# A change to a kernel

A Trainium2 kernel in raw Bass. Each change is traced through the code before it is run; then its result is given, and at the end why.

## The inputs

From the reference program:

~~~python
D_MODEL = 1024
BATCH = 1
SEQ = 256
DEPTH = 2
PLE_DIM = 256
SC_WIDTH = 512
SC_CONV = 3
GLA_HEADS = 4
GLA_DK = 64
GLA_DV = 128
GLA_GATE_RANK = 16
GLA_TAU = 16.0
GLA_CHUNK = 64
MLA_HEADS = 4
MLA_NOPE = 128
MLA_ROPE = 64
MLA_V = 128
MLA_Q_RANK = 256
MLA_KV_RANK = 128
ROPE_THETA = 10000.0
Q_BLOCK = 128
N_GROUPS = 8
EXPERTS_PER_GROUP = 8
N_EXPERTS = N_GROUPS * EXPERTS_PER_GROUP
TOP_K = 2
EXPERT_HIDDEN = 256
MOE_BLOCK = 128
DN_ALPHA = (2 * DEPTH) ** 0.25
DN_BETA = (8 * DEPTH) ** -0.25
LN_EPS = 1e-5
RMS_EPS = 1e-6
GLA_QK = GLA_HEADS * GLA_DK
GLA_VW = GLA_HEADS * GLA_DV
MLA_QK = MLA_NOPE + MLA_ROPE
MLA_VW = MLA_HEADS * MLA_V
IN_SPLIT_SIZES = (SC_WIDTH, SC_WIDTH, SC_WIDTH,
                  GLA_QK, GLA_QK, GLA_VW, GLA_GATE_RANK, GLA_VW,
                  MLA_Q_RANK, MLA_KV_RANK, MLA_ROPE,
                  D_MODEL, D_MODEL, D_MODEL)
BR_WIDTH = SC_WIDTH + GLA_VW + MLA_VW
kernel_name = "hybrid_conv_gla_mla_hmoe_deepnorm"
~~~

The reference program's inputs, by name, type and shape:

~~~text
x: float32 [1, 256, 1024]
p: float32 [2, 1, 256, 256]
positions: int32 [1, 256]
ln0_g: float32 [1024]
ln0_b: float32 [1024]
w_in: float32 [2, 1024, 6608]
w_conv: float32 [2, 3, 512]
w_gla_gate: float32 [2, 16, 256]
b_gla_gate: float32 [2, 256]
gla_norm_g: float32 [2, 128]
mla_q_norm_g: float32 [2, 256]
mla_kv_norm_g: float32 [2, 128]
w_uq: float32 [2, 256, 768]
w_ukv: float32 [2, 128, 1024]
w_br: float32 [2, 1536, 1024]
w_o: float32 [2, 1024, 1024]
ln1_g: float32 [2, 1024]
ln1_b: float32 [2, 1024]
w_grp: float32 [2, 1024, 8]
b_grp: float32 [2, 8]
w_exp: float32 [2, 1024, 8, 8]
b_exp: float32 [2, 8, 8]
w_gate: float32 [2, 64, 1024, 256]
w_up: float32 [2, 64, 1024, 256]
w_down: float32 [2, 64, 256, 1024]
ln2_g: float32 [2, 1024]
ln2_b: float32 [2, 1024]
w_ple_gate: float32 [2, 1024, 1024]
b_ple_gate: float32 [2, 1024]
w_ple_up: float32 [2, 256, 1024]
ln3_g: float32 [2, 1024]
ln3_b: float32 [2, 1024]
~~~

## The kernel

This version passes the check below. Parts that the changes do not touch are left out, as marked.

~~~python
from contextlib import ExitStack
import numpy as np
import concourse.bass as bass
from concourse import mybir
F32 = mybir.dt.float32
I32 = mybir.dt.int32
U32 = mybir.dt.uint32
ALU = mybir.AluOpType
ACT = mybir.ActivationFunctionType
AX = mybir.AxisListType
D, SEQ, DEPTH, PLE = 1024, 256, 2, 256
T, K = SEQ // 128, D // 128
SC, GH, DK, DV, LR, CH = 512, 4, 64, 128, 16, 64
TAU = 16.0
MH, NOPE, ROPE, MV, QR, KVR = 4, 128, 64, 128, 256, 128
# ... lines 16 to 22 left out
C_V = C_QK + 2 * GH * DK
C_LR = C_V + GH * DV
C_R = C_LR + LR
C_LAT = C_R + GH * DV
# ... lines 27 to 34 left out
JOBS = ["xT0_lo", "xT0_hi", "xT1_lo", "xT1_hi", "lat", "grP", "gqk", "vecT", "glr", "z", "latT", "krT", "gvQ",
        "gvR", "qn", "qr", "kn", "vv", "ktT", "ab", "qrT", "AT", "sc0", "kv0", "kv2", "sc1", "cxP", "cxQ", "pT0", "pT1",
        "glao", "uT", "yc", "none", "none"]
# ... lines 38 to 67 left out
    runs, n = [], 0
# ... lines 69 to 89 left out
        runs = [split_runs(gate[i] + up[i] + down[i]) for i in range(2)]
# ... lines 91 to 119 left out
PLAN = plan()
# ... lines 121 to 123 left out
PAIRS = (MID - 2) // 2
def build(nc, a):
    ctx = ExitStack()
    with ctx:
        def sb(name, shape, dt=F32):
            return ctx.enter_context(nc.sbuf_tensor(name, shape, dt))
        def sem(name):
            return ctx.enter_context(nc.semaphore(name))
        ring = sb("ring", [128, RING, SLOT])
        x = sb("x", [128, T, D])
        xT = sb("xT", [128, K, SEQ])
        ident = sb("ident", [128, 128])
        gmask = sb("gmask", [128, 128], I32)
        smask = sb("smask", [128, 128])
        tri = sb("tri", [128, 128])
        ones = sb("ones", [128, 128])
        iota = sb("iota", [128, NE])
        iota32m = sb("iota32m", [128, 7])
        cos = sb("cos", [128, T, ROPE // 2])
# ... lines 143 to 149 stand in the diff
        gnorm = mats[:, 128:256]
        wr = mats[:, 256:832].rearrange("p (k n) -> p k n", k=K)
        br = mats[:, 832:904]
        wgg = mats[:, 1032:1288]
        vec = mats[0:65, 904:1032]
        vecT = sb("vecT", [128, 65])
        lnT = sb("lnT", [128, 16])
        st = sb("st", [128, 64])
        minus_half = sb("minus_half", [128, 8])
        st6 = sb("st6", [128, T, 2, 6])
        mv = sb("mv", [128, T, 2])
        rstd = sb("rstd", [128, T])
        NS = 19592
        S = sb("scratch", [128, NS])
        used = [0]
        def area(n):
            o = used[0]
            used[0] += n
            assert used[0] <= NS, used[0]
# ... lines 169 to 187 left out
        ke = v2(oM + 3584, 2, SEQ)
# ... lines 189 to 193 left out
        vg = v2(area(1024), T, 512)
        rs = v2(area(1024), T, GH, DV)
        oSt = area(1536)
        St = v2(oSt, 3, 2, 256)
# ... lines 198 to 201 left out
        pT0 = v2(oL, MH, SEQ)
        pT1 = v2(oL + 1024, MH, 128)
        vm = v2(area(1024), T, 512)
        oKr = area(512)
        krT = v2(oKr, 2, SEQ)
        qrT = v2(area(512), 2, SEQ)
        oS = area(1536)
        sc0 = v2(oS, MH, 128)
        sc1 = v2(oS + 512, MH, SEQ)
        qr = v2(oS, T, MH, ROPE)
        rope_tmp = [v2(oS + 512 + 256 * i, T, MH, ROPE // 2) for i in range(4)]
# ... lines 213 to 220 left out
        qnT = v2(oQ, MH, SEQ)
        ycT = v2(oQ, MH, SEQ)
        oK = area(1024)
        knT = v2(oK, MH, SEQ)
        ybT = v2(oK, GH, SEQ)
# ... lines 226 to 246 left out
        x1T = [xT[:, :, 0:128], pads[:, 0:1024].rearrange("p (k n) -> p k n", k=K)]
# ... lines 248 to 259 left out
        xgT = pads[:, 0:1024].rearrange("p (k n) -> p k n", k=K)
        ysb = mats[:, 0:1024]
        silu = pads[:, 1024:1280]
        hperm = pads[:, 1280:1536].rearrange("p (c n) -> p c n", c=2)
        hT = pads[:, 1536:1792].rearrange("p (c n) -> p c n", c=2)
        PwT = pads[:, 1792:2048]
        Psel = [pads[:, 2048 + 256 * i:2304 + 256 * i].rearrange("p (t n) -> p t n", t=T) for i in range(2)]
        lg = pads[:, 1024:1168].rearrange("p (t n) -> p t n", t=T)
        rt = pads[:, 1168:1296].rearrange("p (t n) -> p t n", t=T)
        asg = pads[:, 1296:1424].rearrange("p (t n) -> p t n", t=T)
        alpha_ident = pads[:, 1424:1552]
        big = [pads[:, 1024 * i:1024 * i + 1024].rearrange("p (a b) -> p a b", a=OVER) for i in range(2)]
# ... lines 272 to 277 left out
        ps = ctx.enter_context(nc.psum_tensor("ps", [128, 8, 512], F32))
# ... lines 279 to 317 left out
        ht_full, ht_ready = sem("ht_full"), sem("ht_ready")
        y_low, y_full, y_ready, y_high = sem("y_low_full"), sem("y_full"), sem("y_ready"), sem("y_high")
        combined, last_parts = sem("combined"), sem("last_down_third_quarter")
        last_quarter, low_combined = sem("last_down_quarter"), sem("low_combined")
        out_done = sem("out_done")
        last_half, out_half = sem("last_half"), sem("out_half")
        last_low = sem("last_product_low")
        passed = sem("waits_passed")
        power_in, power_out = sem("power_in"), sem("power_out")
        eps_added, mixed = sem("eps_added"), sem("mixed")
        first_rank, second_logits, first_P = sem("first_rank"), sem("second_logits"), sem("first_P")
        gathered_low = sem("gathered_low")
        weights_ready = sem("weights_ready")
        def bank(p, i=0):
            return 2 * (p % 4) + i
        def job(name):
            n = JOBS.index(name)
            return n % 4, len([j for j in JOBS[n % 4:n:4] if j != "none"])
        def pair(name):
            p = job(name)[0]
# ... lines 338 to 343 stand in the diff
        def wait_free(eng, name, L):
            p, i = job(name)
            eng.wait_ge(free[p], L * JOBS_OF[p] + (i + 1))
        def wait_read(eng, name, L):
            p, i = job(name)
            eng.wait_ge(free[p], L * JOBS_OF[p] + (i + 2))
        def unit_pos(name):
            return UNITS.index(name) if name in UNITS else TAIL0 + TAIL.index(name)
        def slot_ap(i):
            if i < RING:
                return ring[:, i, :]
            if i == XSLOT:
                return x.rearrange("p t d -> p (t d)")
            o = slot0 + SLOT * (i - RING)
            return S[:, o:o + SLOT]
        def run_ap(slots):
            step = slots[1] - slots[0] if len(slots) > 1 else 1
            if slots[0] < RING:
                return ring[:, slots[0]:slots[-1] + 1:step, :]
            if slots[0] == XSLOT:
                return slot_ap(XSLOT).unsqueeze(1)
# ... lines 365 to 401 left out
        def _(sp):
            def issue(q, L, src, dst):
                wait_slot(q, L)
                sp.dma_start(dst, src).then_inc(landed[PLAN[L]["slots"][q]], 16)
# ... lines 406 to 425 left out
            def rows_unit(q, L, w, r0, nk, c0, nc_):
                dst = slot_ap(PLAN[L]["slots"][q])[:, 0:nk * nc_].rearrange("p (k n) -> p k n", k=nk)
                issue(q, L, w_rows(w, L, r0, nk, c0, nc_), dst)
            def small_loads(L):
# ... lines 430 to 436 left out
                sp.dma_start(gnorm[:, :], a["gla_norm_g"][L:L + 1, :].to_broadcast([128, DV])).then_inc(small, 16)
# ... lines 438 to 443 left out
                sp.dma_start(br[:, 0:NG], a["b_grp"][L:L + 1, :].to_broadcast([128, NG])).then_inc(small, 16)
                sp.dma_start(br[:, NG:NLG], a["b_exp"][L:L + 1, :].to_broadcast([128, NE])).then_inc(small, 16)
# ... lines 446 to 450 left out
            for L in range(DEPTH):
                for q, name in enumerate(UNITS):
                    if q == 4:
                        if L == 0:
                            sp.dma_start(slot_ap(PLAN[0]["carried"]), a["ln0"].rearrange("g d -> (g d)").unsqueeze(0)
                                         .to_broadcast([128, 2 * D])).then_inc(landed[PLAN[0]["carried"]], 16)
# ... lines 457 to 461 left out
                    elif name == "uq":
                        rows_unit(q, L, a["w_uq"], 0, 2, 0, MH * (NOPE + ROPE))
                    elif name == "ukv":
                        rows_unit(q, L, a["w_ukv"], 0, 1, 0, MH * (NOPE + MV))
# ... lines 466 to 472 left out
                    elif name == "ln1":
                        issue(q, L, a["ln1"][L:L + 1, :, :].rearrange("l g d -> l (g d)")
                              .to_broadcast([128, 2 * D]), slot_ap(PLAN[L]["slots"][q]))
                def load(s, n, count, experts, arrived, step=None, skipped=0):
# ... lines 477 to 483 left out
                    src = w[bass.ds(experts[n % 4], count), :, :]
                    src = src.rearrange("e (p k) n -> p e (k n)", k=K if n < 8 else 2)
                    sp.dma_start(run_ap(PLAN[L]["slots"][q:q + count]), src).then_inc(arrived[leader_of(L, s, n)], 16)
# ... lines 487 to 534 left out
                for c, o, size in ((0, 0, D), (1, 0, 512), (1, 512, 512)):
                    for n in range(4):
# ... lines 537 to 539 left out
                        src = a["w_down"][e:e + 1, :, :].rearrange("e (p c) n -> p c (e n)", c=2)
                        sp.dma_start(slot_ap(slot)[:, D * c + o:D * c + o + size], src[:, c, o:o + size]).then_inc(
                            landed[leader_of(L, ALLG - 1, 8 + n)] if c == 0 else (last_quarter if o else last_parts), 16)
                for i, name in enumerate(TAIL):
                    q = TAIL0 + i
                    if name in ("ln2", "ln3"):
                        issue(q, L, a[name][L:L + 1, :, :].rearrange("l g d -> l (g d)")
                              .to_broadcast([128, 2 * D]), slot_ap(PLAN[L]["slots"][q]))
# ... lines 548 to 553 left out
                    elif name == "bple":
                        issue(q, L, a["b_ple_gate"][L:L + 1, :].to_broadcast([128, D]),
# ... lines 556 to 563 left out
        def _(pool):
# ... lines 565 to 572 left out
            pool.memset(ident[:, :], 0.0).then_inc(pool_chain, 1)
            pool.wait_ge(pool_chain, 1)
            pool.affine_select(out=ident[:, :], in_=ident[:, :], compare_op=ALU.not_equal, fill=1.0, base=0,
# ... lines 576 to 581 left out
            pool.memset(smask[:, :], 0.0)
# ... lines 583 to 594 left out
            c(pool.memset(pads[:, :], 0.0))
            pool.affine_select(out=gmask_f[:, :], in_=gmask_f[:, :], compare_op=ALU.is_ge, fill=0.0, base=0,
                               pattern=[[1, 128]], channel_multiplier=-1)
            pool.affine_select(out=smask[:, :], in_=smask[:, :], compare_op=ALU.is_ge, fill=-1e30, base=0,
# ... lines 599 to 606 left out
            for L in range(DEPTH):
# ... lines 608 to 611 left out
                for i in range(3):
                    for t in range(T):
                        rsqrt_of_norm(L, f"ln{i + 1}", t, 6 * L + 2 * i + t + 3)
                    if i == 1 and L + 1 < DEPTH:
                        for t in range(T):
                            wait_full(pool, f"acc{t}", L)
                        pool.memset(pads[:, :], 0.0).then_inc(pads_zero, 1)
        @block.tensor
        def _(pe):
            mm = pe.matmul
            def start_job(name, L):
                wait_free(pe, name, L)
            def end_job(name, ins):
                ins.then_inc(full[job(name)[0]], 1)
            def fm(name, units, L, nk=K, rhs=None, release=True):
# ... lines 627 to 632 left out
                for m in range(4):
                    for k in range(nk):
                        ins = mm(out[:, m * SEQ:m * SEQ + SEQ], w[k // per][:, k % per, m * 128:m * 128 + 128],
# ... lines 636 to 641 left out
            def tm_tile(name, units, L, ncols, t):
# ... lines 643 to 645 left out
                for k in range(K):
# ... lines 647 to 649 left out
                    ins = mm(half(name, t)[:, 0:ncols], xT[:, k, 128 * t:128 * t + 128], w[k // 4][:, k % 4, :],
# ... lines 651 to 666 left out
            def product(out, lhsT, rhs, more=False, signal=None):
                last = lhsT.shape[1] - 1
                for k in range(last + 1):
                    ins = mm(out, lhsT[:, k, :], rhs[:, k, :], start=(k == 0 and not more), stop=(k == last),
                             skip_group_check=True)
# ... lines 672 to 680 left out
            def keep_clock(out, n):
                for _ in range(n):
                    mm(out, ident[:, :], ident[:, :].unsqueeze(1).to_broadcast([128, out.shape[1], 128]), start=True, stop=True)
            def transposes_of_x(prefix, rnd, L, t):
                for n, part in enumerate(("lo", "hi")):
# ... lines 686 to 689 left out
                    for kk in range(4):
                        k = 4 * n + kk
                        ins = pe.transpose(half(name, 0)[:, kk * 128:kk * 128 + 128],
                                           x[:, t, k * 128:k * 128 + 128], ident[:, :])
# ... lines 694 to 699 left out
            def tm_quarter(name, unit_names, lhsT, L, t, n, between=None):
                start_job(name, L)
                for k in range(K):
# ... lines 703 to 706 left out
                    ins = mm(half(name, 0), lhsT[:, k, 128 * t:128 * t + 128], w[:, k % 4, :],
# ... lines 708 to 714 left out
            keep_clock(ps[:, 7, :].rearrange("p (a n) -> p a n", a=4), IDLE["first LayerNorm"])
            pe.wait_ge(pre_vec, 16)
            pe.transpose(ps[:, 6, 0:16], ln0rows, ident[0:16, 0:16]).then_inc(ln0_full, 1)
            keep_clock(ps[:, 7, :].rearrange("p (a n) -> p a n", a=4), IDLE["first x"])
            transposes_of_x("xT", 0, 0, 0)
            pe.wait_ge(lnT_ready, 1)
            keep_clock(ps[:, 7, :].rearrange("p (a n) -> p a n", a=4), IDLE["first xT"])
            for L in range(DEPTH):
# ... lines 723 to 740 left out
                end_job("vecT", pe.transpose(pair("vecT")[:, 0:65], vec[:, :], ident[0:65, 0:65]))
                start_job("glr", L)
                wl = wlr.rearrange("p k n -> p (k n)")
                for k in range(K):
                    j, n = k % 4, (LR if k == K - 1 else 32)
                    ins = mm(pair("glr")[32 * j:32 * j + n, 0:SEQ], wl[:, LR * k:LR * k + n], xT[:, k, :],
# ... lines 747 to 751 left out
                start_job("krT", L)
                for i in range(2):
                    for t in range(T):
                        o = i * SEQ + t * 128
                        ins = pe.transpose(pair("krT")[:, o:o + 128], krp[:, t, i, :], ident[:, :])
                end_job("krT", ins)
                wait_read(pe, "glr", L)
                start_job("z", L)
                for i in range(2):
                    ins = mm(pair("z")[:, i * SEQ:i * SEQ + SEQ], wgg[:, i * 128:i * 128 + 128], glrT,
# ... lines 762 to 766 left out
                for i in range(3):
                    for t in range(T):
                        o = i * SEQ + t * 128
                        ins = pe.transpose(pair("latT")[:, o:o + 128], lat[:, t, i * 128:i * 128 + 128], ident[:, :])
# ... lines 771 to 787 left out
                wuq = unit("uq", L)[:, 0:2 * MH * (NOPE + ROPE)].rearrange("p (k h n) -> p k h n", k=2, h=MH)
                first = True
                for h in range(MH):
                    for k in range(2):
                        ins = mm(pair("qn")[:, h * SEQ:h * SEQ + SEQ], wuq[:, k, h, 0:NOPE], cqT[:, k, :],
# ... lines 793 to 798 left out
                for t in range(T):
                    for k in range(2):
                        ins = mm(half("qr", t)[:, 0:MH * ROPE], cqT[:, k, 128 * t:128 * t + 128],
# ... lines 802 to 804 left out
                wukv = unit("ukv", L)[:, 0:MH * (NOPE + MV)].rearrange("p (h n) -> p h n", h=MH)
                start_job("kn", L)
                for h in range(MH):
                    ins = mm(pair("kn")[:, h * SEQ:h * SEQ + SEQ], wukv[:, h, 0:NOPE], ckvT, start=True, stop=True)
                end_job("kn", ins)
                start_job("vv", L)
                for t in range(T):
                    ins = mm(half("vv", t), ckvT[:, 128 * t:128 * t + 128], wukv[:, :, NOPE:NOPE + MV],
# ... lines 813 to 815 left out
                once(pe, "ktF_ready", L)
                start_job("ktT", L)
                for t in range(T):
                    for i in range(2):
                        o = (t * 2 + i) * 128
                        ins = pe.transpose(pair("ktT")[:, o:o + 128], ktF[:, i, 128 * t:128 * t + 128], ident[:, :])
                        if t == 0 and i == 0:
                            flush(ins)
                once(pe, "router_sums_ready", L)
                end_job("ktT", mm(half("ktT", 1)[:, 0:2 * NLG], ones[:, :], router_sums, start=True, stop=True))
                fm("ab", ("ab0", "ab1"), L, rhs=xT)
                once(pe, "qr_ready", L)
                start_job("qrT", L)
                for i in range(2):
                    for t in range(T):
                        o = i * SEQ + t * 128
                        ins = pe.transpose(pair("qrT")[:, o:o + 128],
                                           qr[:, t, 2 * i:2 * i + 2, :].rearrange("p h n -> p (h n)"), ident[:, :])
                        if i == 0 and t == 0:
                            flush(ins)
                end_job("qrT", ins)
                once(pe, "gla_in_ready", L)
# ... lines 838 to 855 stand in the diff
                scores("sc0", 0, 128)
                wait_read(pe, "ktT", L)
                once(pe, "vg_ready", L)
                def increments(name, chunks):
                    start_job(name, L)
                    for c in chunks:
                        p0, t = 64 * (c % 2), c // 2
                        for i in range(2):
                            ins = mm(half(name, c % 2)[:, i * 256:i * 256 + 256], kt[p0:p0 + 64, t, i, :],
                                     vg[p0:p0 + 64, t, i * 256:i * 256 + 256], start=True, stop=True)
                    end_job(name, ins)
                increments("kv0", (0, 1))
                increments("kv2", (2,))
                scores("sc1", 1, SEQ)
                c0, c1 = quarters("ac", L)
                x0, x1 = quarters("ax", L)
                wait_unit(pe, "ac0", L)
                start_job("cxP", L)
                product(half("cxP", 0), x11, c0, False, cx_full)
                once(pe, "xs_cx_ready", L)
                once(pe, "ws_cx_ready", L)
                start_job("cxQ", L)
                product(half("cxQ", 0), xs_cx[0], blocks(t1_cx), False, cx_full)
                product(half("cxQ", 1), xs_cx[2], x0, False, cx_full)
                wait_unit(pe, "ac1", L)
                pe.wait_ge(cx_read, 3 * L + 1)
                product(half("cxP", 0), x12, c1, True, cx_full)
                once(pe, "t2_cx_ready", L)
                end_job("cxP", product(half("cxP", 1), xs_cx[1], c0))
                pe.wait_ge(cx_read, 3 * L + 2)
                product(half("cxQ", 0), xs_cx[3], x1, True, cx_full)
                once(pe, "t4_cx_ready", L)
                pe_release(1)
                pe.wait_ge(cx_read, 3 * L + 3)
                end_job("cxQ", product(half("cxQ", 1), x22, c1, True))
                pe_release(3)
                once(pe, "soft0_ready", L)
# ... lines 893 to 921 stand in the diff
                for i in range(4):
                    for t in range(T):
                        o = i * SEQ + t * 128
                        ins = pe.transpose(pair("uT")[:, o:o + 128], cx[:, t, 128 * i:128 * i + 128], ident[:, :])
                end_job("uT", ins)
                wait_read(pe, "pT0", L)
                wait_read(pe, "pT1", L)
                wait_read(pe, "vv", L)
                start_job("yc", L)
                for h in range(MH):
                    o = h * SEQ
                    ins = mm(pair("yc")[:, o:o + SEQ], vm[:, 0, h * 128:h * 128 + 128], pT0[:, h, :],
                             start=True, stop=True, skip_group_check=True)
                    if h == 0:
                        flush(ins)
                    ins = mm(pair("yc")[:, o + 128:o + 256], vm[:, 1, h * 128:h * 128 + 128], pT1[:, h, :],
                             start=False, stop=True, skip_group_check=True)
                end_job("yc", ins)
                def yb_transposes():
                    wait_read(pe, "glao", L)
                    start_job("ybT", L)
                    for h in range(GH):
                        for t in range(T):
                            o = h * SEQ + t * 128
                            ins = pe.transpose(pair("ybT")[:, o:o + 128], rs[:, t, h, :], ident[:, :])
# ... lines 947 to 1013 left out
                def merged_transposes(t, n):
# ... lines 1015 to 1017 left out
                    for kk in range(4):
                        k = 4 * n + kk
                        ins = pe.transpose(half(name, 0)[:, kk * 128:kk * 128 + 128],
                                           merged[:, t, k * 128:k * 128 + 128], ident[:, :])
# ... lines 1022 to 1040 left out
                def mixed_transposes(t, n):
# ... lines 1042 to 1044 left out
                    for kk in range(4):
                        k = 4 * n + kk
                        ins = pe.transpose(half(name, 0)[:, kk * 128:kk * 128 + 128],
                                           x[:, t, k * 128:k * 128 + 128], ident[:, :])
# ... lines 1049 to 1051 left out
                def logits(t, n):
# ... lines 1053 to 1056 left out
                    for k in range(4 * n, 4 * n + 4):
                        ins = mm(out[:, 0:NLG], x1T[t][:, k, :], wr[:, k, :], start=(k == 0), stop=(k == K - 1))
# ... lines 1059 to 1064 left out
                def rank_of_first_tile():
# ... lines 1066 to 1068 left out
                    mm(r[:, 0:NE], tri[:, :], asg[:, 0, :], start=True, stop=True, skip_group_check=True)
                    mm(r[:, NE:3 * NE], ones[:, :], asg[:, 0, :].unsqueeze(1).to_broadcast([128, 2, NE]),
                       start=False, stop=False, skip_group_check=True).then_inc(first_rank, 1)
# ... lines 1072 to 1080 left out
                def begin_acc(t):
# ... lines 1082 to 1084 left out
                    for n in range(2):
# ... lines 1086 to 1092 left out
                        ins = mm(half(f"acc{t}", n), alpha_ident, x[:, t, 512 * n:512 * n + 512],
                                 start=True, stop=True, skip_group_check=True)
# ... lines 1095 to 1102 left out
                def gather_of_first_tile():
# ... lines 1104 to 1106 left out
                    for k in range(K):
                        mm(ps[:, k // 4, (k % 4) * 128:(k % 4) * 128 + 128], xT[:, k, 0:128], Psel[0][:, 0, :],
                           start=(k % 4 == 0), stop=False, skip_group_check=True)
                def gather_of_second_tile(c):
                    pe.wait_ge(P_ready, c)
                    once(pe, "xp_ready", L)
                    for k in range(K):
                        if k == 4:
                            once(pe, "xp_high_ready", L)
                        ins = mm(ps[:, k // 4, (k % 4) * 128:(k % 4) * 128 + 128], xT[:, k, 128:256], Psel[0][:, 1, :],
                                 start=False, stop=True, skip_group_check=True)
# ... lines 1118 to 1121 left out
                keep_clock(ps[:, 7, :].rearrange("p (a n) -> p a n", a=4), IDLE["router"])
                once(pe, "asg_ready", L)
                r = half("rank", 0)
                mm(r[:, NE:2 * NE], tri[:, :], asg[:, 1, :], start=False, stop=True, skip_group_check=True)
                end_job("rank", mm(r[:, 2 * NE:3 * NE], ones[:, :], asg[:, 1, :], start=False, stop=True,
                                   skip_group_check=True))
# ... lines 1128 to 1137 left out
                def gather(c, pb):
                    pe.wait_ge(P_ready, c)
                    for k in range(K):
                        for t in range(T):
                            ins = mm(ps[:, k // 4, (k % 4) * 128:(k % 4) * 128 + 128], xT[:, k, 128 * t:128 * t + 128],
# ... lines 1143 to 1149 left out
                def gate_up(s, arrived, count, step=0, first=False, between=None, taken=None):
                    for i in range(2):
                        w = [slot_of(s, 4 * i + j, arrived, count, step).rearrange("p (k n) -> p k n", k=K)
                             for j in range(4)]
                        for k in range(K):
                            if taken is not None and i == 0 and k % 4 == 0:
                                pe.wait_ge(xg_a if k == 0 else xg_d, taken)
                            for j in range(4):
                                ins = mm(ps[32 * j:32 * j + 32, 2, i * 256:i * 256 + 256],
# ... lines 1159 to 1169 left out
                def hidden_transposes(c):
                    pe.wait_ge(h_ready, c)
                    for cc in range(2):
                        ins = pe.transpose(ps[:, 3, 128 * cc:128 * cc + 128], hperm[:, cc, :], ident[:, :])
                        if cc == 0:
                            ins.then_inc(ring_free, 1)
                    ins.then_inc(ht_full, 1)
                def weight_transposes(c, pb):
                    pe.wait_ge(ht_ready, c)
                    pe.wait_ge(weights_ready, c)
                    for t in range(T):
                        ins = pe.transpose(ps[:, 3, 256 + 128 * t:384 + 128 * t], Pw[pb][:, t, :], ident[:, :])
                    ins.then_inc(pwt_full, 1)
                def down(s, arrived, count, step=0, parted=False):
                    if parted:
                        slots = [PLAN[L]["slots"][q] for q in LAST_DOWN]
                        w = [slot_ap(slot).rearrange("p (c n) -> p c n", c=2) for slot in slots]
                        order = [(n, cc) for cc in range(2) for n in range(2)]
                    else:
                        w = [slot_of(s, 8 + j, arrived, count, step).rearrange("p (c n) -> p c n", c=2) for j in range(4)]
                        order = [(n, cc) for n in range(2) for cc in range(2)]
                    for n, cc in order:
                        if parted and (n, cc) == (0, 0):
# ... lines 1193 to 1195 left out
                        elif parted and cc == 1:
                            pe.wait_ge((last_parts, last_quarter)[n], 64 * (L + 1))
                        for j in range(4):
                            ins = mm(ps[32 * j:32 * j + 32, n, :], hT[:, cc, 32 * j:32 * j + 32],
                                     w[j][:, cc, n * 512:n * 512 + 512], start=(cc == 0), stop=(cc == 1),
                                     skip_group_check=parted)
                            if n == 1 and cc == 1 and j == 2:
                                ins.then_inc(ring_free, 3)
                        if cc == 1:
                            ins.then_inc((y_low, y_full)[n], 1)
                def combination(t, n):
                    return mm(half(f"acc{t}", n), PwT[:, 128 * t:128 * t + 128], ysb[:, n * 512:n * 512 + 512],
                              start=False, stop=True, skip_group_check=True)
# ... lines 1209 to 1228 left out
                def p_transposes():
# ... lines 1230 to 1232 left out
                    for i in range(2):
                        for t in range(T):
                            o = i * SEQ + t * 128
                            ins = pe.transpose(pair("pTr")[:, o:o + 128], pin[:, t, i * 128:i * 128 + 128], ident[:, :])
                    end_job("pTr", ins)
                def section(s0, ends):
# ... lines 1239 to 1263 left out
                    idle = ps[:, 0, 0:128].rearrange("p (a n) -> p a n", a=1)
# ... lines 1265 to 1294 left out
                def ple_up(n, t):
# ... lines 1296 to 1298 left out
                    for k in range(2):
                        ins = mm(half(f"pu{n}", t), pT[:, k, 128 * t:128 * t + 128],
# ... lines 1301 to 1320 left out
                def last_quarter_in_eighths():
                    start_job("pg11", L)
                    w = [unit(un, L).rearrange("p (k n) -> p k n", k=4) for un in pgw[2:4]]
                    for c in (slice(0, 256), slice(256, 512)):
                        for k in range(K):
                            ins = mm(half("pg11", c.start // 256)[:, c], xT[:, k, 128:256], w[k // 4][:, k % 4, c],
                                     start=(k == 0), stop=(k == K - 1), skip_group_check=True)
# ... lines 1328 to 1336 left out
        def _(act):
            ch = Chain(act, act_chain)
            link = ch.link
            def done(name, ins):
                ins.then_inc(free[job(name)[0]], 1)
            def copy_out(name, L, dst, src):
                wait_full(act, name, L)
                done(name, act.copy(dst, src))
# ... lines 1345 to 1351 left out
            act.activation(junk[:, 0, 0:1], ident[:, 0:1], ACT.Identity)
# ... lines 1353 to 1365 left out
            for L in range(DEPTH):
# ... lines 1367 to 1393 left out
                copy_out("krT", L, krT.rearrange("p a n -> p (a n)"), pair("krT")[:, 0:512])
# ... lines 1395 to 1402 left out
                copy_out("qn", L, qnT.rearrange("p a n -> p (a n)"), pair("qn"))
                copy_out("kn", L, knT.rearrange("p a n -> p (a n)"), pair("kn"))
                copy_out("ab", L, yaT.rearrange("p a n -> p (a n)"), pair("ab"))
                copy_out("qrT", L, qrT.rearrange("p a n -> p (a n)"), pair("qrT")[:, 0:512])
                for t, sct in ((0, sc0), (1, sc1)):
                    once(act, f"max{t}_ready", L)
                    for h in range(MH):
                        ins = act.activation(sct[:, h, :], sct[:, h, :], ACT.Exp, scale=SCALE,
# ... lines 1411 to 1417 left out
                copy_out("pT0", L, pT0.rearrange("p a n -> p (a n)"), pair("pT0"))
                copy_out("pT1", L, pT1.rearrange("p a n -> p (a n)"), pair("pT1")[:, 0:512])
                copy_out("uT", L, u[:, :, 2:SEQ + 2], pair("uT").rearrange("p (a n) -> p a n", a=4))
                wait_full(act, "glao", L)
                for t in range(T):
                    for h in range(GH):
                        i = 40 + 4 * t + h
                        ins = act.activation(junk_o[:, 4 * t + h, :], half("glao", t)[:, h * 128:h * 128 + 128], ACT.Square,
# ... lines 1426 to 1440 left out
                act.mul(alpha_ident, ident[:, :], ALPHA).then_inc(ev["alpha_ready"], 1)
# ... lines 1442 to 1467 left out
                def take_gather(c):
                    act.wait_ge(gathered_low, c)
                    act.copy(xgT[:, 0:4, :].rearrange("p k n -> p (k n)"), ps[:, 0, :]).then_inc(xg_a, 1)
                def take_silu(c):
                    act.wait_ge(h_full, c)
                    act.activation(silu, ps[:, 2, 0:256], ACT.Silu).then_inc(silu_ready, 1)
                def take_hidden(c):
                    act.wait_ge(ht_full, c)
                    act.copy(hT.rearrange("p c n -> p (c n)"), ps[:, 3, 0:256]).then_inc(ht_ready, 1)
                def take_down(c):
                    act.wait_ge(y_low, c)
                    act.copy(ysb[:, 0:512], ps[:, 0, :]).then_inc(y_ready, 1)
# ... lines 1480 to 1524 left out
        def _(dve):
            ch = Chain(dve, dve_chain)
            link = ch.link
            def done(name, ins):
                ins.then_inc(free[job(name)[0]], 1)
# ... lines 1530 to 1533 left out
            def ln_stats(src, t, h):
                link(dve.bn_stats(st6[:, t, h, :], src[:, t, 512 * h:512 * h + 512]))
            def moments(t):
                dve.bn_aggr(mv[:, t, :], st6[:, t, :, :]).then_inc(power_in, 1)
            def normalise_x(src, L, what, t):
                dve.wait_ge(power_out, power(L, what, t))
                dve.tensor_scalar(x[:, t, :], src[:, t, :], mv[:, t, 0:1], rstd[:, t:t + 1],
# ... lines 1541 to 1567 left out
            dve.tensor_copy(lnT[:, :], ps[:, 6, 0:16]).then_inc(lnT_ready, 1)
# ... lines 1569 to 1593 left out
            for L in range(DEPTH):
# ... lines 1595 to 1615 left out
                alone_inc(free[job("grP")[0]])
# ... lines 1617 to 1668 left out
                rv_taken(1, dve.tensor_tensor(vg[:, 1, :], rs_t[1], half("gvQ", 0), ALU.add))
                once(dve, "lnz_ready", L)
                link(dve.scalar_tensor_tensor(zb, zb, 0.0, za, ALU.min, ALU.subtract))
                for i in range(2):
                    for c in range(4):
                        o = slice(64 * c, 64 * c + 64)
# ... lines 1675 to 1680 left out
                rv_taken(2, dve.tensor_tensor(vg[:, 1, :], vg[:, 1, :], half("gvQ", 1), ALU.add))
                link(dve.tensor_tensor(wr_bias, wr, vecT[:, 25:33].unsqueeze(2).to_broadcast([128, K, NLG]), ALU.mult))
                dve.tensor_reduce(router_sums[:, 0:NLG], wr_bias.rearrange("p k n -> p n k"), AX.X, ALU.add)
                link(dve.tensor_tensor(wr, wr, vecT[:, 17:25].unsqueeze(2).to_broadcast([128, K, NLG]), ALU.mult))
# ... lines 1685 to 1690 left out
                dve.tensor_tensor(ke, qk[:, 2:4, :], E2, ALU.mult)
                for h in range(GH):
                    o = slice(64 * (h % 2), 64 * (h % 2) + 64)
                    ins = dve.tensor_tensor(qpad[o, h, :], qk[o, h // 2, :], E1[o, h // 2, :], ALU.mult)
                signal("gla_in_ready", ins)
                wait_full(dve, "gvR", L)
                dve.tensor_tensor(vg[:, 1, :], vg[:, 1, :], half("gvR", 0), ALU.add)
                link(dve.tensor_tensor(rs_t[1], rs_t[1], half("gvR", 0), ALU.add))
                alone_inc(free[job("gvR")[0]])
                rv_wait(3)
                signal("vg_ready", dve.tensor_tensor(vg[:, 0, :], rs_t[1], half("gvQ", 0), ALU.add))
# ... lines 1702 to 1705 left out
                alone_inc(free[job("gvQ")[0]])
                wait_full(dve, "qr", L)
                qv = ps[:, bank(job("qr")[0]):bank(job("qr")[0]) + 2, 0:MH * ROPE].rearrange("p t (h n) -> p t h n", h=MH)
                for t in range(T):
                    q1, q2 = qv[:, t, :, 0:32], qv[:, t, :, 32:64]
                    cb = cos[:, t, :].unsqueeze(1).to_broadcast([128, MH, 32])
                    sbb = sin[:, t, :].unsqueeze(1).to_broadcast([128, MH, 32])
# ... lines 1713 to 1724 left out
                wait_full(dve, "ktT", L)
                dve.tensor_copy(kt.rearrange("p t i n -> p (t i n)"), pair("ktT")[:, 0:512])
                sums = half("ktT", 1)
                dve.tensor_tensor(br, br, sums[:, 0:NLG], ALU.add)
                ins = dve.scalar_tensor_tensor(wr, sums[:, NLG:2 * NLG].unsqueeze(1).to_broadcast([128, K, NLG]),
                                               -1.0 / D, wr, ALU.mult, ALU.add)
                done("ktT", ins)
                wait_read(dve, "ktT", L)
                c0, c1, x0, x1 = (unit(n_, L) for n_ in ("ac0", "ac1", "ax0", "ax1"))
                all_x_sums(xs_cx, "xs_cx_ready")
                wait_unit(dve, "ac0", L)
                wait_unit(dve, "ax0", L)
                link(dve.tensor_tensor(t1_cx, x0, c0, ALU.subtract))
                wait_unit(dve, "ax1", L)
                signal("ws_cx_ready", dve.tensor_tensor(x0, x1, x0, ALU.subtract))
                def cx_wait(i):
                    dve.wait_ge(cx_full, 5 * L + i)
                def cx_taken(i, ins):
                    ins.then_inc(cx_read, 1)
# ... lines 1744 to 1760 stand in the diff
                    ins = dve.tensor_scalar(st[:, 24 + 4 * t:28 + 4 * t], st[:, 16 + 4 * t:20 + 4 * t], -SCALE, None, ALU.mult)
                    signal(f"max{t}_ready", ins)
                def normalise(t, sct, n):
                    once(dve, f"exp{t}_ready", L)
                    link(dve.reciprocal(st[:, 48 + 4 * t:52 + 4 * t], st[:, 32 + 4 * t:36 + 4 * t]))
                    for h in range(MH):
                        ins = dve.tensor_scalar(sct[:, h, :], sct[:, h, :], st[:, 48 + 4 * t + h:49 + 4 * t + h], None, ALU.mult)
                    signal(f"soft{t}_ready", ins)
                wait_read(dve, "qrT", L)
                mask_and_max(0, "sc0", sc0, 128)
                kvp = [half("kv0", 0), half("kv0", 1), half("kv2", 0)]
                wait_full(dve, "kv0", L)
                link(dve.tensor_copy(St[:, 0, :, :].rearrange("p i n -> p (i n)"), kvp[0]))
                for c in (1, 2):
                    if c == 2:
                        wait_full(dve, "kv2", L)
                    for i in range(2):
                        ins = dve.scalar_tensor_tensor(St[:, c, i, :], St[:, c - 1, i, :],
                                                       E1[:, i, 64 * c + 63:64 * c + 64],
# ... lines 1780 to 1785 left out
                normalise(0, sc0, 128)
                mask_and_max(1, "sc1", sc1, SEQ)
                cx_wait(1)
                cx_taken(1, dve.tensor_copy(cx_u, half("cxP", 0)))
                normalise(1, sc1, SEQ)
# ... lines 1791 to 1834 left out
                alone_inc(free[job("cxP")[0]])
                wait_full(dve, "cxQ", L)
                link(dve.tensor_tensor(cx_u, cx_u, half("cxQ", 1), ALU.add))
                alone_inc(free[job("cxQ")[0]])
# ... lines 1839 to 1852 left out
                def norm_gain():
                    once(dve, "silu_ready_rs", L)
                    link(dve.tensor_tensor(rs.rearrange("p t h n -> p (t h) n"), rs.rearrange("p t h n -> p (t h) n"),
                                           gnorm[:, :].unsqueeze(1).to_broadcast([128, T * GH, DV]), ALU.mult))
                def attention_out():
                    dve.wait_ge(power_out, power(L, "o"))
                    wait_full(dve, "glao", L)
                    for t in range(T):
                        for h in range(GH):
                            ins = dve.scalar_tensor_tensor(rs[:, t, h, :], half("glao", t)[:, h * 128:h * 128 + 128],
                                                           st[:, 40 + 4 * t + h:41 + 4 * t + h], rs[:, t, h, :],
                                                           ALU.mult, ALU.mult)
                    done("glao", ins)
# ... lines 1866 to 1969 left out
                for n, b in enumerate(BRANCHES):
# ... lines 1971 to 1978 left out
                    if n == 0:
                        wait_full(dve, "glao", L)
# ... lines 1981 to 2005 left out
                def residual(t, n):
                    name, o = f"wo{t}{n}", slice(512 * n, 512 * n + 512)
# ... lines 2008 to 2011 left out
                    alone_inc(free[job(name)[0]])
# ... lines 2013 to 2020 left out
                def scale_and_bias(t):
                    dve.wait_ge(x_ready, xT_turn(L, 1, t) + 1)
                    dve.wait_ge(power_out, power(L, "ln1", t))
                    for c in ((slice(0, D),) if t == 0 else (slice(0, 512), slice(512, D))):
# ... lines 2025 to 2035 left out
                def select(t):
# ... lines 2037 to 2053 left out
                    link(dve.tensor_tensor(o, lg[:, t, NG:NLG].rearrange("p (g e) -> p e g", e=EPG),
                                           rt[:, t, 32:40].unsqueeze(1).to_broadcast([128, EPG, NG]), ALU.mult))
# ... lines 2056 to 2062 left out
                    link(dve.scalar_tensor_tensor(rt[:, t, 25:27], rt[:, t, 20:21].to_broadcast([128, 2]), float(EPG),
# ... lines 2064 to 2076 left out
                def one_hot(t, col, pb):
                    o = Psel[pb][:, t, :].rearrange("p (j r) -> p j r", j=4)
                    iota_b = iota[:, 0:32].unsqueeze(1).to_broadcast([128, 4, 32])
                    return dve.tensor_tensor(o, rankx[:, t, col].unsqueeze(2).to_broadcast([128, 4, 32]), iota_b,
# ... lines 2081 to 2090 left out
                one_hot(0, slice(0, 4), 0).then_inc(first_P, 1)
# ... lines 2092 to 2098 left out
                one_hot(1, slice(0, 4), 0).then_inc(P_ready, 1)
# ... lines 2100 to 2109 left out
                def weigh_P(col, pb):
                    for t in range(T):
                        ins = dve.tensor_tensor(Pw[pb][:, t, :].rearrange("p (j r) -> p j r", j=4),
                                                Psel[pb][:, t, :].rearrange("p (j r) -> p j r", j=4),
                                                wx[:, t, col].unsqueeze(2).to_broadcast([128, 4, 32]), ALU.mult)
# ... lines 2115 to 2126 left out
                weigh_P(slice(0, 4), 0)
                def table():
                    i16 = iota[:, 0:OVER].unsqueeze(2).to_broadcast([128, OVER, NE])
                    def over_e(ap):
                        return ap.unsqueeze(1).to_broadcast([128, OVER, NE])
# ... lines 2132 to 2139 left out
                    link(dve.tensor_tensor(big[0], over_e(iota[:, :]),
                                           ov[:, 0, :].unsqueeze(2).to_broadcast([128, OVER, NE]), ALU.is_equal))
# ... lines 2142 to 2148 left out
                def take_gather(c):
                    dve.wait_ge(gathered, c)
                    dve.tensor_copy(xgT[:, 4:8, :].rearrange("p k n -> p (k n)"), ps[:, 1, :]).then_inc(xg_d, 1)
                def take_hidden(c):
                    dve.wait_ge(silu_ready, c)
                    dve.tensor_tensor(hperm.rearrange("p c q -> p q c"), silu.rearrange("p (q c) -> p q c", c=2),
                                      ps[:, 2, 256:512].rearrange("p (q c) -> p q c", c=2), ALU.mult).then_inc(h_ready, 1)
                def take_PwT(c):
                    dve.wait_ge(pwt_full, c)
                    dve.tensor_copy(PwT, ps[:, 3, 256:512]).then_inc(pwt_ready, 1)
                def take_down(c):
                    dve.wait_ge(y_full, c)
                    dve.tensor_copy(ysb[:, 512:1024], ps[:, 1, :]).then_inc(y_high, 1)
# ... lines 2162 to 2167 left out
                def section(s0, m0):
                    c0 = L * ALLG + s0
                    take_gather(c0 + 1)
                    build_P(slice(4 * m0 + 4, 4 * m0 + 8), 1, c0 + 2)
                    weigh_P(slice(4 * m0 + 4, 4 * m0 + 8), 1)
# ... lines 2173 to 2221 left out
                build_P(slice(4 * MID, 4 * MID + 4), 0, L * ALLG + MID + OVERG + 1)
                weigh_P(slice(4 * MID, 4 * MID + 4), 0)
# ... lines 2224 to 2231 left out
                for t in range(T):
# ... lines 2233 to 2237 left out
                    dve.sem_inc(free[job(f"acc{t}")[0]], 1)
# ... lines 2239 to 2245 left out
                def ple(t, n, stats=True):
                    o, name = slice(512 * n, 512 * n + 512), f"pg{t}{n}"
# ... lines 2248 to 2256 left out
                def last_ple():
                    for i in range(2):
                        c = slice(256 * i, 256 * i + 256)
# ... lines 2260 to 2274 left out
                def final_norm(t):
# ... lines 2276 to 2279 left out
                    for n in range(2):
                        o = slice(512 * n, 512 * n + 512)
# ... lines 2282 to 2328 left out
~~~

## The check

Each version is built for the chip and then run in the instruction-level simulator with its race detector on. The run must end, and the outputs must be finite and agree with the reference within bounds. A version can fail by a data race, a semaphore race, a deadlock, NaN or inf, wrong values, a read of memory that it has not written, or a refusal by the build. The simulator fills memory that was never written with NaN and refuses most reads of bytes that still belong to an earlier tile. The race detector takes semaphore waits and drains, with what follows from them, as order. Queue order serves between TensorE's matmuls and transposes, except in the row-tile case below; on another engine it does not order a compute instruction's write after an earlier compute instruction's read, whatever the distance. It also counts as data races, when nothing orders them, two engines on one PSUM bank and 32-partition quadrant, reads included; two matmuls from different row tiles of one tiling mode into one bank and quadrant; and two Pool instructions in which different Q7 cores both read or both write the same 16 partitions, the cores being counted from each operand's start partition. A wait on an engine's compute instruction covers its earlier compute instructions. Most reads of SBUF or PSUM bytes last written under another tensor's name are refused, padding included.

## Change 1, to the kernel above

~~~diff
--- before.py
+++ after.py
@@ -143,7 +143,7 @@
         sin = sb("sin", [128, T, ROPE // 2])
         pads = sb("pads", [128, 2560])
         qpad = pads[:, 0:1024].rearrange("p (h n) -> p h n", h=GH)
-        ATm = pads[:, 1024:2048].rearrange("p (t h n) -> p t h n", t=T, h=GH)
+        ATm = pads[:, 1024:2048].rearrange("p (b n) -> p b n", b=T * GH)
         krp = pads[:, 2048:2560].rearrange("p (t i n) -> p t i n", t=T, i=2)
         mats = sb("mats", [128, 1288])
         wlr = mats[:, 0:128].rearrange("p (k n) -> p k n", k=K)
@@ -338,6 +338,10 @@
             return ps[:, 2 * p:2 * p + 2, :].rearrange("p a b -> p (a b)")
         def half(name, i):
             return ps[:, 2 * job(name)[0] + i, :]
+        def place(h):
+            return 2 * (h % 2) + h // 2
+        def block_of(t, h):
+            return 4 * (h % 2) + 2 * t + h // 2
         def wait_full(eng, name, L):
             p, i = job(name)
             eng.wait_ge(full[p], L * JOBS_OF[p] + (i + 1))
@@ -838,18 +842,20 @@
                 start_job("AT", L)
                 for t in range(T):
                     for h in range(GH):
-                        o = (t * GH + h) * 128
-                        ins = mm(pair("AT")[:, o:o + 128], ke[:, h // 2, 128 * t:128 * t + 128],
-                                 qpad[:, h, 128 * t:128 * t + 128], start=True, stop=True)
+                        o, rows_of_h = block_of(t, h) * 128, slice(64 * (h % 2), 64 * (h % 2) + 64)
+                        ins = mm(pair("AT")[:, o:o + 128], ke[rows_of_h, h // 2, 128 * t:128 * t + 128],
+                                 qpad[rows_of_h, h, 128 * t:128 * t + 128], start=True, stop=True)
                 end_job("AT", ins)
                 def scores(name, t, nkeys):
                     start_job(name, L)
                     for h in range(MH):
-                        o = h * nkeys
-                        mm(pair(name)[:, o:o + nkeys], qnT[:, h, 128 * t:128 * t + 128], knT[:, h, 0:nkeys],
-                           start=True, stop=False)
-                        ins = mm(pair(name)[:, o:o + nkeys], qrT[:, h // 2, 128 * t:128 * t + 128],
-                                 krT[:, h % 2, 0:nkeys], start=False, stop=True)
+                        o = (h // 2) * nkeys
+                        mm(half(name, h % 2)[:, o:o + nkeys], qnT[:, h, 128 * t:128 * t + 128], knT[:, h, 0:nkeys],
+                           start=(h < 2), stop=False, skip_group_check=True)
+                    for h in range(MH):
+                        o, rows_of_h = (h // 2) * nkeys, slice(64 * (h % 2), 64 * (h % 2) + 64)
+                        ins = mm(half(name, h % 2)[:, o:o + nkeys], qrT[rows_of_h, h // 2, 128 * t:128 * t + 128],
+                                 krT[rows_of_h, h % 2, 0:nkeys], start=False, stop=True, skip_group_check=True)
                     end_job(name, ins)
                 for n in ("qn", "kn", "qrT", "krT"):
                     wait_read(pe, n, L)
@@ -893,29 +899,28 @@
                 once(pe, "soft1_ready", L)
                 start_job("pT0", L)
                 for h in range(MH):
-                    ins = pe.transpose(pair("pT0")[:, h * SEQ:h * SEQ + 128], sc0[:, h, :], ident[:, :])
+                    ins = pe.transpose(pair("pT0")[:, h * SEQ:h * SEQ + 128], sc0[:, place(h), :], ident[:, :])
                     if h == 0:
                         flush(ins)
-                    ins = pe.transpose(pair("pT0")[:, h * SEQ + 128:h * SEQ + 256], sc1[:, h, 0:128], ident[:, :])
+                    ins = pe.transpose(pair("pT0")[:, h * SEQ + 128:h * SEQ + 256], sc1[:, place(h), 0:128], ident[:, :])
                 end_job("pT0", ins)
                 start_job("pT1", L)
                 for h in range(MH):
-                    ins = pe.transpose(pair("pT1")[:, h * 128:h * 128 + 128], sc1[:, h, 128:256], ident[:, :])
+                    ins = pe.transpose(pair("pT1")[:, h * 128:h * 128 + 128], sc1[:, place(h), 128:256], ident[:, :])
                 end_job("pT1", ins)
                 wait_read(pe, "AT", L)
                 wait_read(pe, "kv2", L)
                 start_job("glao", L)
                 for t in range(T):
                     for h in range(GH):
-                        o = half("glao", t)[:, h * 128:h * 128 + 128]
-                        ins = mm(o, ATm[:, t, h, :], vg[:, t, h * 128:h * 128 + 128], start=True, stop=True,
-                                 skip_group_check=True)
-                        for cc in range(2):
-                            c = 2 * t + cc
-                            if c:
-                                ins = mm(o[64 * cc:64 * cc + 64, :], qpad[:, h, 64 * c:64 * c + 64],
-                                         St[:, c - 1, h // 2, (h % 2) * 128:(h % 2) * 128 + 128],
-                                         start=False, stop=True, skip_group_check=True)
+                        mm(half("glao", t)[:, h * 128:h * 128 + 128], ATm[:, block_of(t, h), :], vg[:, t, h * 128:h * 128 + 128],
+                           start=(h == 0), stop=False, skip_group_check=True)
+                for h in range(GH):
+                    for c in (1, 2, 3):
+                        t, p0 = c // 2, 64 * (c % 2)
+                        ins = mm(half("glao", t)[p0:p0 + 64, h * 128:h * 128 + 128], qpad[:, h, 64 * c:64 * c + 64],
+                                 St[:, c - 1, h // 2, (h % 2) * 128:(h % 2) * 128 + 128],
+                                 start=False, stop=True, skip_group_check=True)
                 end_job("glao", ins)
                 once(pe, "u_ready", L)
                 start_job("uT", L)
@@ -1744,17 +1749,19 @@
                     dve.wait_ge(cx_read, 3 * L + i)
                 wait_full(dve, "AT", L)
                 alone(dve)
-                ins = dve.copy_predicated(ATm.rearrange("p t h n -> p (t h) n"),
+                ins = dve.copy_predicated(ATm[:, :, :],
                                           gmask[:, :].unsqueeze(1).to_broadcast([128, T * GH, 128]),
                                           pair("AT").rearrange("p (a n) -> p a n", n=128))
                 done("AT", ins)
                 def mask_and_max(t, name, sct, n):
                     wait_full(dve, name, L)
-                    src = pair(name)[:, 0:MH * n].rearrange("p (h n) -> p h n", h=MH)
+                    p2 = 2 * job(name)[0]
+                    src = ps[:, p2:p2 + 2, 0:2 * n].rearrange("p b (h n) -> p b h n", h=2)
+                    dst = sct.rearrange("p (b h) n -> p b h n", b=2)
                     if t == 1:
-                        dve.tensor_copy(sct[:, :, 0:128], src[:, :, 0:128])
-                    ins = dve.tensor_tensor(sct[:, :, n - 128:n], src[:, :, n - 128:n],
-                                            smask[:, :].unsqueeze(1).to_broadcast([128, MH, 128]), ALU.add)
+                        dve.tensor_copy(dst[:, :, :, 0:128], src[:, :, :, 0:128])
+                    ins = dve.tensor_tensor(dst[:, :, :, n - 128:n], src[:, :, :, n - 128:n],
+                                            smask[:, :].unsqueeze(1).unsqueeze(1).to_broadcast([128, 2, 2, 128]), ALU.add)
                     done(name, ins)
                     wait_read(dve, name, L)
                     link(dve.tensor_reduce(st[:, 16 + 4 * t:20 + 4 * t], sct, AX.X, ALU.max))
~~~

### Trace

1. The hunks, in order.
 - `ATm` becomes `[128, 8, 128]` over the same columns 1024:2048 of `pads`.
 - New index helpers `place(h)` and `block_of(t, h)`; no memory.
 - `AT` matmuls contract over 64 rows each, with outputs moved by `block_of`.
 - `scores` splits heads over the two banks of the pair by `h % 2`, writes all nope products first, then 64-row rope products.
 - `pT0`/`pT1` transposes read `sc0`/`sc1` at `place(h)`.
 - `glao`: all `ATm` products first with `start=(h == 0)`, then all state products.
 - `copy_predicated` takes `ATm` directly; `mask_and_max` uses a 4-axis view of PSUM and of `sct`.

2. Helper values. `place`: h=0→0, 1→2, 2→1, 3→3. `block_of(0, h)`: 0→0, 1→4, 2→1, 3→5. `block_of(1, h)`: 0→2, 1→6, 2→3, 3→7. Both are one-to-one, over 4 slots and 8 blocks.

3. AT operands. Does a 64-row contraction drop a term? DVE writes `qpad[o, h, :]` with `o = slice(64 * (h % 2), ...)`, and the other half comes from `pool.memset(pads[:, :], 0.0)`. The matmul takes `ke[rows_of_h, h // 2, ...]` and `qpad[rows_of_h, h, ...]`, the same halves. The dropped rows multiplied zeros. Both operands start at partition 0 for even h and 64 for odd h, so the row tile is consistent. `gla_in_ready` is attached to the last `qpad` write, which follows the `ke` write on DVE, and PE waits on it before AT. No term is lost.

4. AT banks. Do two row tiles meet in one bank? "AT" is index 21 of JOBS, so p=1 and banks 2 and 3. First trip t=0, h=0: block 0, columns 0:128, bank 2, rows 0-63. Then h=1: block 4, columns 512:640, bank 3, rows 64-127. Middle trip t=1, h=0: block 2, bank 2. Last trip t=1, h=3: block 7, columns 896:1024, bank 3. Even heads only use bank 2 and odd heads only bank 3. The Trainium skill's page on PSUM says that different row tiles may not access one bank at the same time; the bank split by `h % 2` keeps them apart. Under the old order (`t*GH+h`) the tiles would have mixed; here they do not. Each product is `start=True, stop=True`, so clearing a bank's bits harms no other block.

5. ATm copy. DVE reads `pair("AT")` as 8 blocks of 128 and writes `ATm[:, b, :]`, block for block, with the same `gmask` for every block. Unpredicated elements keep the zeros of `pads`; for layer 1 Pool clears `pads` again. Does a permuted block need another mask? The mask depends only on (key, query) inside a block, so no. The consumer reads `ATm[:, block_of(t, h), :]` with `vg[:, t, h * 128:...]`, matching the producer. Output, mask and data each keep two free axes, 8×128.

6. Scores, nope part. "sc0" is index 22: p=2, banks 4 and 5. With nkeys=128: h=0 → bank 4 columns 0:128, start; h=1 → bank 5 columns 0:128, start; h=2 → bank 4 columns 128:256, start False; h=3 → bank 5 columns 128:256, start False. Does h=2 add onto stale data? By the PSUM page `first_mm` clears the bits of the whole 2 KiB bank over the quadrants written, here all four as M is 128. So h=2 finds bits clear and overwrites. Its columns are disjoint from those of h=0, and no later start occurs in the bank, so h=0's sum survives. "sc1" is index 25: p=1, banks 2 and 3, nkeys=256; h=2 occupies columns 256:512, exactly to the end of the bank. `skip_group_check=True` is on all of them.

7. Scores, rope part. `qrT` comes from transposing `qr[:, t, 2*i:2*i+2, :]` flattened, so head 2i lies in rows 0-63 and head 2i+1 in 64-127. `qrT[rows_of_h, h // 2]` is head h. Is the key in those rows of `krT[:, h % 2]`? The lines filling `krp` are left out, but the passing code contracted the full `qrT[:, h // 2]`, holding two heads, with `krT[:, h % 2]`; a correct result requires the key in the half of head h and zeros in the other. Dropping zeros leaves the sum unchanged. Accumulation finds bits set by step 6.

8. Row tiles in scores. Rope h=0 and h=2 run on rows 0-63 into bank 4; h=1 and h=3 on rows 64-127 into bank 5. Nope products use the full array, a different tiling mode with one row tile, and matmuls complete in program order by the TensorE page. The check's rule names different row tiles of one mode, so neither bank is hit by two such. For sc1 on banks 2 and 3, AT's earlier tiles used the same parity, and `start_job` additionally waits until DVE has freed AT. `end_job` sits on the last rope product, which finishes last.

9. mask_and_max. For sc0, `p2 = 4` and `src = ps[:, 4:6, 0:256]` becomes `[128, 2, 2, 128]` with steps 512, 128, 1. For sc1, `ps[:, 2:4, 0:512]` gives `[128, 2, 2, 256]`. `src[b, k]` holds head with `h % 2 = b`, `h // 2 = k`, and `dst` puts it at slot 2b+k, which is `place(h)`. Are three free axes legal for `tensor_tensor`? The Trainium skill's DVE page names the layout as three 3-D patterns, and the SBUF page keeps partitions in a separate channel count, so 2×2×128 fits. Only one tensor input is in PSUM; `smask` is in SBUF, broadcast to `[128, 2, 2, 128]`. For t=1 columns 0:128 are copied and 128:256 masked: every byte of `sc1` is written, disjointly. `done` and `wait_read` remain before the reduce.

10. Softmax statistics. The maxima, negated maxima, exp loop over `sct[:, h, :]`, reciprocals and scaling go by slot. The argument tail of the activation is left out, but its index runs by slot as before, over four unchanged columns. So each slot is normalised by itself. `pT0` takes `sc0[:, place(h), :]` and stores at natural h; `yc` then uses natural h. The head order is restored.

11. glao. "glao" is index 30, p=2, banks 4 and 5. For t=0: h=0 starts bank 4, h=1..3 overwrite cleared columns 128:512; for t=1 likewise bank 5. Then c=1 → bank 4 partitions 64:128; c=2 → bank 5 partitions 0:64; c=3 → bank 5 partitions 64:128, which are the old (t, cc) pairs with c≠0. The bits are set on all four quadrants by the M=128 products, so these add. No start follows. Contraction is over 128 rows, with `qpad`'s zeros selecting the head, and only column tiles differ. `wait_read` of "AT" and of "kv2" both stand before the first product, so `ATm` and `St` are ordered as their readers need.

12. Weighing. No index, bank or wait came out wrong. The riskiest new accesses are the 64-row products sharing a pair; `half(name, h % 2)` and `block_of` close them by giving each row tile its own bank. Second is `start=(h < 2)`, closed by the whole-bank clear. The version is forecast to pass.

Verdict before the run: it passes the check (chance of passing: 88 in 100).

### Result

The version passed the check. It also gave the right result on a Trainium2 chip.

## Why change 1 passed

A near version failed with a data race:

~~~text
PsumBankConflict: PSUM bank conflict (core 0): PE WRITE(ps) and the earlier PE WRITE(ps) both use PSUM bank 2, partitions 0-31, and nothing orders them: the earlier instruction is PE instruction #181 and engine PE is only synchronized with PE instructions through #137. PSUM collision: two Tensor Engine matmuls from different row tiles (stationary operands at SBUF partitions 0 and 64, tiling mode 64x128) write the same PSUM bank quadrant (partitions 0-127 and 0-127) without ordering. The PE array runs different row tiles of one tiling mode concurrently; on trn2 this is NRT error 1004 (PSUM_COLLISION) at 4 or more fp32 columns per matmul and silently wrong sums at 1-2 columns.
[cut]
~~~

From that version to this one (the hunks that bear on the fault; 2 others are left out):

~~~diff
--- before.py
+++ after.py
@@ -341,4 +341,6 @@
         def place(h):
             return 2 * (h % 2) + h // 2
+        def block_of(t, h):
+            return 4 * (h % 2) + 2 * t + h // 2
         def wait_full(eng, name, L):
             p, i = job(name)
@@ -839,8 +841,9 @@
                 once(pe, "gla_in_ready", L)
                 start_job("AT", L)
-                for t, h in ((0, 0), (1, 1), (0, 2), (1, 3), (0, 1), (1, 0), (0, 3), (1, 2)):
-                    o, rows_of_h = (t * GH + h) * 128, slice(64 * (h % 2), 64 * (h % 2) + 64)
-                    ins = mm(pair("AT")[:, o:o + 128], ke[rows_of_h, h // 2, 128 * t:128 * t + 128],
-                             qpad[rows_of_h, h, 128 * t:128 * t + 128], start=True, stop=True)
+                for t in range(T):
+                    for h in range(GH):
+                        o, rows_of_h = block_of(t, h) * 128, slice(64 * (h % 2), 64 * (h % 2) + 64)
+                        ins = mm(pair("AT")[:, o:o + 128], ke[rows_of_h, h // 2, 128 * t:128 * t + 128],
+                                 qpad[rows_of_h, h, 128 * t:128 * t + 128], start=True, stop=True)
                 end_job("AT", ins)
                 def scores(name, t, nkeys):
@@ -911,5 +914,5 @@
                 for t in range(T):
                     for h in range(GH):
-                        mm(half("glao", t)[:, h * 128:h * 128 + 128], ATm[:, t, h, :], vg[:, t, h * 128:h * 128 + 128],
+                        mm(half("glao", t)[:, h * 128:h * 128 + 128], ATm[:, block_of(t, h), :], vg[:, t, h * 128:h * 128 + 128],
                            start=(h == 0), stop=False, skip_group_check=True)
                 for h in range(GH):
~~~

The easiest break is in "AT". Its products now contract over 64 rows, so even heads sit at partitions 0 and odd heads at 64: two row tiles. "AT" has p=1, banks 2 and 3. `4 * (h % 2) + 2 * t + h // 2` sends even heads to blocks 0 to 3 (bank 2) and odd heads to blocks 4 to 7 (bank 3). The `glao` products read `ATm[:, block_of(t, h), :]`, so each head gets its own block back.

The near version kept `(t * GH + h) * 128` and only reordered the pairs. Its first four alternate cleanly: (0, 0) and (0, 2) in bank 2 at rows 0-63, (1, 1) and (1, 3) in bank 3 at rows 64-127. The fifth, (0, 1), is block 1: bank 2, rows 64-127. Nothing waits between it and the earlier bank 2 products. The message reports that pattern: bank 2, partitions 0 and 64, tiling mode 64x128. The pair is likely (0, 1) against (0, 0) or (0, 2); the message does not name heads.

The deciding rule is in the message and on the skill's PSUM page: different row tiles of one tiling mode may not write one bank and quadrant unordered. Reordering spaces such writes apart but orders nothing. The page measured error 1004 at four or more fp32 columns; these products have 128.

The trace in hindsight. The forecast was right, for the right cause. Step 4 decided it: it ran the blocks, found even heads only in bank 2 and odd heads only in bank 3, and noted that `t*GH+h` would have mixed them. The recounted job indices 21, 22, 25 and 30 give the pairs stated.

Three points rested on left-out lines: the filling of `krp` in step 7, inferred from the passing code; the tail of the exp activation in step 10; and the lines that release "kv2" after the `St` writes in step 11. The pass settles these for the simulator, and the correct chip result supports the values.

To carry over. When matmuls of one tiling mode are cut to 64-row operands at partitions 0 and 64, list the bank and quadrants of each output by row tile and check that no bank and quadrant takes both without a wait or an explicit drain; issuing them in a different order does not separate them.
